# A change to a kernel

A Trainium2 kernel in raw Bass. Each change is traced through the code before it is run; then its result is given, and at the end why.

## The inputs

From the reference program:

~~~python
D_MODEL = 1024
BATCH = 1
SEQ = 256
DEPTH = 1
D_MIX = D_MODEL
D_A = D_MIX // 2
D_B = D_MIX - D_A
A_GROUPS = 8
A_GROUP_DIM = D_A // A_GROUPS
CHUNK = 128
B_HEADS = 8
HEAD_DIM = D_B // B_HEADS
DILATED_BRANCHES = ((128, 1), (512, 4), (2048, 16))
ROPE_THETA = 10000.0
D_IN = 2 * D_A + 3 * D_B
N_KEYS = 128
N_EXPERTS = N_KEYS * N_KEYS
PEER_HEADS = 8
PEER_TOPK = 16
D_KEY = 256
PEER_TOKEN_BLOCK = 128
EPS = 1e-6
DEPTH_2 = 2
CHUNK_2 = 64
QBLOCK = 128
HEAD_DIM_2 = 64
HEADS_A = 8
HEADS_B = 8
WIDTH_A = HEADS_A * HEAD_DIM_2
WIDTH_B = HEADS_B * HEAD_DIM_2
D_MIX_2 = WIDTH_A + WIDTH_B
IDX_HEADS = 8
IDX_DIM = 64
TOPK_MAX = 256
N_BUCKETS = 32
MAX_DISTANCE = 128
ALPHA = (2.0 * DEPTH_2) ** 0.25
DN_BETA = (8.0 * DEPTH_2) ** -0.25
LN_EPS = 1e-5
SPLIT_SIZES = (WIDTH_A, WIDTH_A, WIDTH_A, WIDTH_A,
               WIDTH_B, WIDTH_B, WIDTH_B, WIDTH_B,
               IDX_HEADS * IDX_DIM, IDX_DIM, IDX_HEADS)
N_IN = int(sum(SPLIT_SIZES))
def setup_inputs(seed=0):
    out = dict(first_inputs(seed))
    for name, value in second_inputs(seed + 1).items():
        if name != "x":
            out[name + "_2"] = value
    return out
def setup_inputs(seed=0):
    import zlib
    import numpy as np
    out = dict(_drawn_inputs(seed))
    spreads = {}
    factors = {'ln_v_g': 3.63,
     'ln_v_b': 3.498,
     'b_spatial': 3.227,
     'out_norm_a_g': 3.397,
     'out_norm_b_g': 3.49,
     'norm2_g': 3.085,
     'final_norm_g': 2.819,
     'rel_bias_2': 6.848}
    for name, (base, spread) in spreads.items():
        noise = np.random.default_rng([zlib.crc32(name.encode()), seed]).standard_normal(out[name].shape)
        drawn = base * np.exp(spread * noise) if base else spread * noise
        out[name] = __import__('jax').numpy.asarray(drawn.astype(out[name].dtype))
    for name, factor in factors.items():
        out[name] = (out[name] * factor).astype(out[name].dtype)
    return out
~~~

## The kernel

This version passes the check below. Parts that the changes do not touch are left out, as marked.

~~~python
import math
from contextlib import ExitStack
import numpy as np
import concourse.bass as bass
from concourse import mybir
F32 = mybir.dt.float32
F32R = mybir.dt.float32r
U32 = mybir.dt.uint32
ALU = mybir.AluOpType
ACT = mybir.ActivationFunctionType
AX = mybir.AxisListType
P = 128
T = 256
NB = T // P
# ... lines 15 to 18 left out
NK = 128
TOPK = 16
LAYERS = 2
EPS = 1e-6
LN_EPS = 1e-5
SCALE = HD ** -0.5
ALPHA = (2.0 * LAYERS) ** 0.25
BIG = 1e30
# ... lines 27 to 38 stand in the diff
SPAN = 2 * T
TABLE = NH * SPAN
def constants():
    parts = {}
    parts["ident"] = np.eye(P)
    pos = np.arange(T, dtype=np.float32)
# ... lines 45 to 50 left out
    gap = np.abs(np.arange(T)[:, None] - np.arange(T)[None, :])
    seen = (gap <= 64).astype(np.float64) + (gap % 4 == 0) + (gap % 16 == 0)
    parts["dilated"] = rows(np.where(seen > 0, np.log(np.maximum(seen, 1)), -BIG))
    parts["iota"] = np.tile(np.arange(P), (P, 1))
# ... lines 55 to 61 left out
    rel = np.arange(SPAN) - (T - 1)
# ... lines 63 to 65 left out
    hot = np.zeros((P, SPAN))
# ... lines 67 to 71 left out
    for name, a in parts.items():
        where[name] = (at, a.shape[1])
        at += a.shape[1]
    return where, np.concatenate([np.asarray(a, np.float32) for a in parts.values()], 1)
EARLY = 2 * NB * HD + NB * T + SPAN
U_IN = 0
# ... lines 78 to 89 stand in the diff
FIRST_COLUMNS = (2, 3, 4, 1, 0)
def first_plan():
    before = {3: [("relative", 0)], 10: [("turned", 0)], 11: [("scores", 0)], 13: [("exps", 0)], 15: [("probs", 0)],
              16: [("values", 0), ("center_v", 0)], 17: [("root_v", 0), ("scores", 1)], 18: [("scale_v", 0)],
              19: [("exps", 1), ("spatial", 0)]}
    steps = []
    for n in range(4 * len(FIRST_GROUPS)):
        steps += before.get(n, []) + [("unit", n)]
# ... lines 98 to 101 left out
def layer_plan():
    before = {6: [("index", 0)], 8: [("index", 1)],
              14: [("stick_z", 0)], 15: [("stick_z", 1)], 16: [("stick_exp", 0)], 17: [("stick_exp", 1)],
              18: [("stick_ln", 0)], 19: [("stick_ln", 1)],
              20: [("stick_sp", 0), ("stick_sp", 1), ("bias", 0)], 21: [("tail", 0)], 22: [("tail", 1)],
              23: [("tail_exp", 0), ("scores", 0)], 24: [("tail_exp", 1)], 25: [("exps", 0)],
              27: [("probs", 0), ("bias", 1)], 28: [("values", 0)], 29: [("scores", 1)],
              31: [("exps", 1), ("stick_values", 0)], 33: [("probs", 1)], 35: [("values", 1), ("gate_a", 0)]}
    steps, n = [], 0
    for j, name in enumerate(LAYER_GROUPS):
        for part in range(1 if name == "kI" else 4):
            steps += before.get(n, []) + [("unit", (n, j, part))]
# ... lines 114 to 119 stand in the diff
    if g < G_QUERY:
        return U_OUT + 4 * (g - G_OUT + 1)
    if g < G_LAYER:
        return U_QUERY + 4 * (g - G_QUERY + 1)
    layer, j = divmod(g - G_LAYER, G_PER_LAYER)
    return U_LAYER + layer * UNITS_PER_LAYER + (4 if j == 0 else 4 * j + 1)
def seat(h):
    return (h % 2) * (NH // 2) + h // 2
def program(nc, x, consts, cols, rows, wsT, bsT, skT, w_in, w_out, w_query, exp_u, exp_v, w2, w2_ki, w2_wi, w_out2,
            lng2, rel_bias, scratch, skewed, x_kept, out):
    where, _ = constants()
    with ExitStack() as ctx:
        sb = lambda name, shape, dt=F32: ctx.enter_context(nc.sbuf_tensor(name, shape, dt))
        psum = lambda name, shape: ctx.enter_context(nc.psum_tensor(name, shape, F32))
        sem = lambda name: ctx.enter_context(nc.semaphore(name))
        H = sb("H", [P, NK, T])
        flat = H[:, :, :].rearrange("p a b -> p (a b)")
# ... lines 137 to 139 left out
        def const(name):
            first, n = where[name]
            return cst_early[:, first:first + n] if first < EARLY else cst[:, first - EARLY:first - EARLY + n]
        ident, iota, suffix, ones = const("ident"), const("iota"), const("suffix"), const("ones")
# ... lines 144 to 147 left out
        X = sb("X", [P, NB, D])
# ... lines 149 to 153 left out
        ring = sb("ring", [P, SLOTS, UNIT])
# ... lines 155 to 161 left out
        PICKT = sb("PICKT", [P, 3, T])
        gs = sb("gs", [P, NB, 2, NH])
        Hh = sb("Hh", [P, 2, T], F32R)
        Hl = sb("Hl", [P, 2, T], F32R)
        TG = sb("TG", [P, 2, T])
        WI = sb("WI", [P, NB, NH])
        zeros = sb("zeros", [P, P])
# ... lines 169 to 182 left out
        UA = place(1024).rearrange("p (b d) -> p b d", b=NB)
        VA = place(1024).rearrange("p (b d) -> p b d", b=NB)
        ATT = place(1024).rearrange("p (b d) -> p b d", b=NB)
        VV = place(1024).rearrange("p (b d) -> p b d", b=NB)
# ... lines 187 to 196 left out
        HOT = X[:, :, :].rearrange("p b (n e) -> p b n e", e=P)
# ... lines 198 to 229 left out
        W4 = psum("W4", [P, 4, 512])
        A4 = psum("A4", [P, 4, 512])
        W8 = W4[:, :, :].rearrange("p b (c t) -> p (b c) t", c=2)
        A8 = A4[:, :, :].rearrange("p b (c t) -> p (b c) t", c=2)
        const_in = sem("const_in")
        small_in = [sem(f"small_in{n}") for n in range(4)]
        slot_in = [sem(f"slot_in{n}") for n in range(SLOTS)]
        unit_used = sem("unit_used")
        rest_in = sem("rest_in")
        x1_in, zero_hh, y_zero = sem("x1_in"), sem("zero_hh"), sem("y_zero")
        x_in, late_in, ln_in, bias_out, bias_in = sem("x_in"), sem("late_in"), sem("ln_in"), sem("bias_out"), sem("bias_in")
        wst_in = sem("wst_in")
        dve_step, act_step = sem("dve_step"), sem("act_step")
        sq_done, sqrt_done, rows_ready = sem("sq_done"), sem("sqrt_done"), sem("rows_ready")
        tr_done, tr_act, tr_dve = sem("tr_done"), sem("tr_act"), sem("tr_dve")
        grp_free = [sem("grp_free0"), sem("grp_free1")]
        vn_ready, spat_done, spat_free, a_ready = sem("vn_ready"), sem("spat_done"), sem("spat_free"), sem("a_ready")
        att_scores, att_max, att_exp, att_pT = sem("att_scores"), sem("att_max"), sem("att_exp"), sem("att_pT")
        att_ptA, att_ptD, att_pv, att_out = sem("att_ptA"), sem("att_ptD"), sem("att_pv"), sem("att_out")
        keys_done, keys_act, keys_dve = sem("keys_done"), sem("keys_act"), sem("keys_dve")
        gmax_ready, gexp_done, pick_ready, pickT_done, pickT_ready = (sem(n) for n in (
            "gmax_ready", "gexp_done", "pick_ready", "pickT_done", "pickT_ready"))
# ... lines 252 to 260 stand in the diff
        idx_done, idx_relu, idx_used, mix_ready = (sem(n) for n in ("idx_done", "idx_relu", "idx_used", "mix_ready"))
        stick_out, z_out, z_exp = sem("stick_out"), sem("z_out"), sem("z_exp")
        x_done = sem("x_done")
        zero_ready, layer_x = sem("zero_ready"), sem("layer_x")
        kept, x_saved = sem("kept"), sem("x_saved")
        hi_done, lo_done, tr_lo = sem("hi_done"), sem("lo_done"), sem("tr_lo")
        skew_out = sem("skew_out")
        wi_hi, wi_lo = sem("wi_hi"), sem("wi_lo")
        hh_done, hl_done = sem("hh_done"), sem("hl_done")
# ... lines 270 to 272 left out
        def _(sp):
            unit = [0]
            def load(src):
                u = unit[0]
                if u >= SLOTS:
                    sp.wait_ge(lo_done, u - SLOTS + 1)
                sp.dma_start(ring[:, u % SLOTS, :], src).then_inc(slot_in[u % SLOTS], 16)
                unit[0] += 1
            sp.dma_start(X[:, 0, :], x[0, 0:P, :]).then_inc(x_in, 16)
            for g in FIRST_COLUMNS:
                for j in range(4):
                    load(w_in[g, j])
            for g in range(2):
                for j in range(4):
                    load(w_out[g, j])
# ... lines 288 to 310 stand in the diff
                load(w2[layer, 0, 0]), load(w2[layer, 0, 1]), load(w2[layer, 0, 2]), load(w2[layer, 0, 3])
                load(w2_ki[layer])
                for g in range(1, 9):
                    for j in range(4):
                        load(w2[layer, g, j])
                for g in range(2):
                    for j in range(4):
                        load(w_out2[layer, g, j])
            for tb in range(NB):
                sp.wait_ge(layer_x, NB * (LAYERS - 1) + tb + 1)
                sp.dma_start(out[0, tb * P:(tb + 1) * P, :], X[:, tb, :]).then_inc(x_done, 16)
            sp.wait_ge(x_done, 16 * NB)
        @block.gpsimd
        def _(pool):
            pool.memset(zeros[:], 0.0).then_inc(zero_ready, 1)
# ... lines 326 to 329 left out
            def split_low(u):
                slot = u % SLOTS
                pool.wait_ge(hi_done, u + 1)
                pool.tensor_tensor(ringl[:, slot, :], ring[:, slot, :], ringh[:, slot, :].bitcast(F32), ALU.subtract)\
                    .then_inc(lo_done, 1)
            for u in range(U_PEER1):
# ... lines 336 to 349 left out
                if u == 4 * SLOTS:
                    pool.wait_ge(bias_out, 16)
                    pool.dma_start(bass.AP(skewed.tensor, 0, [[TABLE + 1, P], [1, TABLE]]),
                                   bass.AP(scratch.tensor, 0, [[0, P], [1, TABLE]])).then_inc(skew_out, 16)
                if u == SLOTS:
                    pool.wait_ge(wi_hi, 1)
# ... lines 356 to 368 stand in the diff
            pool.dma_start(FG, rows[:, 1024:2048]).then_inc(ln_in, 16)
            pool.dma_start(LNW, lng2[0]).then_inc(ln_in, 16)
            for u in range(U_LAYER, U_LAYER + SLOTS):
                split_low(u)
            pool.wait_ge(y_added, NB)
            pool.wait_ge(skew_out, 16)
            pool.dma_start(BT, bass.AP(skewed.tensor, T - P - 1, [[TABLE, P], [SPAN, NH], [1, 3 * P]])).then_inc(bias_in, 16)
            for u in range(U_LAYER + SLOTS, U_LAYER + UNITS_PER_LAYER):
                split_low(u)
            for u in range(U_LAYER + UNITS_PER_LAYER, U_LAYER + UNITS_PER_LAYER + SLOTS):
# ... lines 379 to 381 left out
            for u in range(U_LAYER + UNITS_PER_LAYER + SLOTS, U_LAYER + 2 * UNITS_PER_LAYER):
                split_low(u)
        @block.tensor
        def _(pe):
            unit = [0]
            grp = [0]
            def used(ins):
                ins.then_inc(unit_used, 1)
                unit[0] += 1
            def arrived():
                u = unit[0]
                pe.wait_ge(lo_done, u + 1)
# ... lines 394 to 407 left out
            def unit_rows(b0, j):
# ... lines 409 to 416 left out
                pe.wait_ge(lo_done, u + 1)
# ... lines 418 to 422 left out
            def unit_cols(b0, j):
# ... lines 424 to 433 left out
                pe.wait_ge(lo_done, u + 1)
# ... lines 435 to 536 left out
            def up_part(slot, dst, chunks):
                for k in chunks:
                    f = slice(k * P, (k + 1) * P)
                    last = product(dst, (ringh[:, slot, f], ringl[:, slot, f]), (XTh[:, k, :], XTl[:, k, :]),
                                   k == 0, k == KC - 1)
                return last
            def up(slot, bank):
                up_part(slot, W4[:, bank, 0:T], range(KC)).then_inc(unit_used, 1)
            def down(slot, part, final=False):
                for m in range(KC):
                    f = slice(m * P, (m + 1) * P)
                    last = product(A8[:, m, :], (ringh[:, slot, f], ringl[:, slot, f]), (Hh[:, part, :], Hl[:, part, :]),
                                   False, final and m % 2 == 1)
                last.then_inc(unit_used, 1)
            def ahead(i, s):
                pe.wait_ge(lo_done, SLOTS * i + (U_PEER1 + s + 1))
                pe.wait_ge(u_gelu, SLOTS * i + (s + 1))
                up((U_PEER1 + s) % SLOTS, s)
            with pe.Fori(0, U_AHEAD // SLOTS - 1) as i:
                for s in range(SLOTS):
                    ahead(i, s)
            pe.wait_ge(pick_ready, NB)
            for a in range(3):
                for tb in range(NB):
                    last = pe.transpose(A8[:, a, tb * P:(tb + 1) * P], PICK[:, a, tb, :], ident)
            last.then_inc(pickT_done, 1)
            for s in range(SLOTS):
# ... lines 564 to 619 stand in the diff
                    last = pe.transpose(W4[:, 2 * tb + m // 4, (m % 4) * P:(m % 4 + 1) * P], YT[:, m, tb * P:(tb + 1) * P],
                                        ident)
            last.then_inc(y_back, 1)
            unit[0] = U_LAYER
            grp[0] = G_LAYER
            for layer in range(LAYERS):
# ... lines 626 to 633 left out
                for step, arg in layer_plan():
                    r = NB * (layer + 1) + (arg if step in ("scores", "probs", "values") else 0)
                    keys = P * (arg + 1) if step in ("index", "scores") else 0
                    if step == "unit":
                        n, j, part = arg
# ... lines 639 to 741 left out
        def _(act):
# ... lines 743 to 748 left out
            def rms(tb, src, junk, width, slot):
                step(act.activation(junk, src, ACT.Square, accum_out=stat[:, tb, slot:slot + 1]))
                step(act.activation(stat[:, tb, slot + 1:slot + 2], stat[:, tb, slot:slot + 1], ACT.Copy,
                                    scale=1.0 / width, bias=EPS))
# ... lines 753 to 765 left out
            def transposed_high(n, g):
                for c in range(KC):
                    act.wait_ge(tr_done, KC // 2 * n + c // 2 + 1)
                    scale = 1.0 if g is None else gain[:, g, c:c + 1]
                    act.activation(XTh[:, c, :], W8[:, c, :], ACT.Copy, scale=scale).then_inc(tr_act, 1)
            act.dma_start(X[:, 1, :], x[0, P:T, :]).then_inc(x1_in, 16)
# ... lines 772 to 780 left out
            act.activation(w_idx2[:, :, 0, :], w_idx.rearrange("p (c n) -> p c n", n=NH), ACT.Copy).then_inc(wi_hi, 1)
            for step_name, arg in first_plan():
                if step_name == "unit":
                    split_high(U_IN + arg + SLOTS)
                elif step_name == "relative":
                    act.wait_ge(rel_done, 1)
                    act.activation(relrow[0:NH, :], A4[0:NH, 3, :], ACT.Copy).then_inc(rel_out, 1)
                elif step_name == "out" and FIRST_GROUPS[arg] not in "qk":
                    dst, f = {"v": (VV, ACT.Copy), "v_a": (VA, ACT.Gelu_apprx_tanh), "u_a": (UA, ACT.Gelu_apprx_tanh)}[
                        FIRST_GROUPS[arg]]
                    act.wait_ge(unit_used, units_through(arg))
                    for tb in range(NB):
                        act.activation(dst[:, tb, :], A4[:, 2 * (arg % 2) + tb, :], f).then_inc(grp_free[arg % 2], 1)
                elif step_name == "turned":
                    for b in range(2):
                        act.wait_ge(tr_done, 4 + b + 1)
                        act.activation(QKT[:, 2 * b:2 * b + 2, :], W8[:, 2 * b:2 * b + 2, :], ACT.Copy).then_inc(tr_act, 1)
# ... lines 798 to 803 left out
                elif step_name == "probs":
# ... lines 805 to 807 left out
                    act.activation(PT[:, 0:4, :, :].rearrange("p h k t -> p (h k t)"),
                                   W4[:, 0:2, :].rearrange("p a b -> p (a b)"), ACT.Copy).then_inc(att_ptA, 1)
# ... lines 810 to 839 left out
            for tb in range(NB):
                act.wait_ge(keys_done, tb + 1)
                act.activation(SS[:, tb, 0:8, :].rearrange("p n k -> p (n k)"),
                               (W4, A4)[tb][:, 0:2, :].rearrange("p a b -> p (a b)"), ACT.Copy).then_inc(keys_act, 1)
            act.nop().then_inc(u_gelu, SLOTS)
            step(act.activation(primer[:, 0:1], zeros[:, 0:1], ACT.Gelu_apprx_tanh))
            def ahead(i, s):
                slot = (U_PEER1 + s) % SLOTS
                act.wait_ge(unit_used, SLOTS * i + (U_PEER1 + s + 1))
                act.wait_ge(slot_in[slot], 16 * i + 16 * ((U_PEER1 + s) // SLOTS + 2))
                act.activation(ringh[:, slot, :], ring[:, slot, :], ACT.Copy).then_inc(hi_done, 1)
                act.activation(H[:, bass.ds(SLOTS * i + s, 1), :].rearrange("p a t -> p (a t)"), W4[:, s, 0:T],
                               ACT.Gelu_apprx_tanh).then_inc(u_gelu, 1)
            with act.Fori(0, BEFORE_PICKS // SLOTS) as i:
                for s in range(SLOTS):
                    ahead(i, s)
            for tb in range(NB):
                act.wait_ge(gmax_ready, tb + 1)
                act.activation(PICK[:, 2, tb, :], PICK[:, 2, tb, :], ACT.Exp).then_inc(gexp_done, 1)
            for s in range(SLOTS):
                ahead(BEFORE_PICKS // SLOTS, s)
# ... lines 861 to 878 stand in the diff
            act.wait_ge(x_saved, 16)
            act.wait_ge(rest_in, 16)
            def next_high(unit, slot_count, slot):
                act.wait_ge(unit_used, unit)
# ... lines 883 to 942 stand in the diff
                act.wait_ge(y_added, tb + 1)
                rms(tb, X[:, tb, :], MIX[:, tb, :], D, 0)
            split_high(U_LAYER + SLOTS)
            for layer in range(LAYERS):
                g0 = G_LAYER + G_PER_LAYER * layer
                transposed_high(4 + 2 * layer, None)
                destination = {"qI": QIT, "qA": QAT, "kA": KAT, "qB": QBT, "kB": KBT,
                               "vA": VAT, "gA": GAT, "vB": VBT, "gB": GBT}
                for step_name, arg in layer_plan():
                    r = NB * (layer + 1) + (arg if step_name in ("exps", "probs") else 0)
                    if step_name == "unit":
                        split_high(U_LAYER + UNITS_PER_LAYER * layer + arg[0] + SLOTS)
                    elif step_name == "out":
                        name, g = LAYER_GROUPS[arg], g0 + arg
                        act.wait_ge(unit_used, units_through(g))
                        if name == "kI":
                            act.activation(KIT, A4[:, 2 * (g % 2), 0:T], ACT.Copy).then_inc(grp_free[g % 2], 1)
# ... lines 960 to 964 left out
                        else:
                            for tb in range(NB):
                                act.activation(destination[name][:, tb, :], A4[:, 2 * (g % 2) + tb, :],
                                               ACT.Silu if name[0] == "g" else ACT.Copy).then_inc(grp_free[g % 2], 1)
                    elif step_name == "index":
# ... lines 970 to 975 left out
                        act.activation(SM[:, :, 0:keys], W8[:, :, 0:keys], ACT.Relu).then_inc(idx_relu, 1)
# ... lines 977 to 980 left out
                    elif step_name == "stick_ln":
                        act.wait_ge(z_exp, 2 * layer + arg + 1)
                        hs = slice(4 * arg, 4 * arg + 4)
                        act.activation(EA[:, hs, :], EA[:, hs, :], ACT.Ln, bias=1.0).then_inc(z_ln, 1)
# ... lines 985 to 995 left out
                    elif step_name == "probs":
                        act.wait_ge(att_pT, r + 1)
                        act.wait_ge(att_pv, r)
                        act.activation(PT[:, 0:4, 0:arg + 1, :].rearrange("p h k t -> p h (k t)"),
                                       W8[:, 0:4, 0:P * (arg + 1)], ACT.Copy).then_inc(att_ptA, 1)
# ... lines 1001 to 1008 left out
        def _(dve):
# ... lines 1010 to 1020 left out
            def transposed_low(n, g):
                for c in range(KC):
                    dve.wait_ge(tr_act, high_seen[0] + 2 * (c // 2) + 2)
                    scale = 1.0 if g is None else gain[:, g, c:c + 1]
# ... lines 1025 to 1030 left out
            for tb in range(NB):
                r = inverse_root(tb, 0)
                dve.tensor_scalar(XN[:, tb, :], X[:, tb, :], r, None, ALU.mult).then_inc(rows_ready, 1)
            dve.wait_ge(small_in[1], 16)
            transposed_low(0, 0)
            for step_name, arg in first_plan():
                if step_name == "out" and FIRST_GROUPS[arg] in "qk":
                    dve.wait_ge(small_in[0], 16)
                    dve.wait_ge(unit_used, units_through(arg))
                    for tb in range(NB):
                        src = A4[:, 2 * (arg % 2) + tb, :].rearrange("p (h e c) -> p h e c", h=NH, e=2)
# ... lines 1042 to 1096 left out
                elif step_name == "scale_v":
                    for tb in range(NB):
# ... lines 1099 to 1101 left out
                        dve.scalar_tensor_tensor(out=VA[:, tb, :], in0=VA[:, tb, :], scalar=stat[:, tb, 10:11], in1=LVB,
                                                 op0=ALU.mult, op1=ALU.add).then_inc(vn_ready, 1)
                elif step_name == "spatial":
                    dve.wait_ge(small_in[3], 16)
                    for tb in range(NB):
                        dve.wait_ge(spat_done, 1)
                        dve.tensor_tensor(VA[:, tb, :].rearrange("p (g c) -> p g c", g=NH),
                                          W4[:, 2:4, :].rearrange("p b (g t c) -> p t (b g) c", g=4, t=NB)[:, tb, :, :],
                                          bias_s[:, :].unsqueeze(2).broadcast_to([P, NH, HD]), ALU.add).then_inc(spat_free, 1)
                elif step_name == "gating":
                    dve.wait_ge(spat_free, NB)
                    dve.wait_ge(grp_free[0], 2 * 3)
                    for tb in range(NB):
                        dve.tensor_tensor(VA[:, tb, :], VA[:, tb, :], UA[:, tb, :], ALU.mult).then_inc(a_ready, 1)
# ... lines 1116 to 1120 left out
            for tb in range(NB):
                r = inverse_root(tb, 6)
                dve.tensor_scalar(MIX[:, tb, 512:1024], ATT[:, tb, :], r, None, ALU.mult).then_inc(rows_ready, 1)
            transposed_low(2, 2)
            for g in (G_OUT, G_OUT + 1):
                dve.wait_ge(unit_used, units_through(g))
# ... lines 1127 to 1132 left out
            dve.nop().then_inc(kept, NB)
            for tb in range(NB):
                r = inverse_root(tb, 0)
                dve.tensor_scalar(XN[:, tb, :], X[:, tb, :], r, None, ALU.mult).then_inc(rows_ready, 1)
            transposed_low(3, 1)
            for n in range(4):
                g = G_QUERY + n
                dve.wait_ge(unit_used, units_through(g))
                dve.tensor_copy(QT[:, 4 * n + 2:4 * n + 4, :], A8[:, 4 * (g % 2) + 2:4 * (g % 2) + 4, :])\
                    .then_inc(grp_free[g % 2], 1)
            for tb in range(NB):
                dve.wait_ge(keys_done, tb + 1)
                dve.tensor_copy(SS[:, tb, 8:16, :].rearrange("p n k -> p (n k)"),
                                (W4, A4)[tb][:, 2:4, :].rearrange("p a b -> p (a b)")).then_inc(keys_dve, 1)
# ... lines 1147 to 1164 left out
            for tb in range(NB):
# ... lines 1166 to 1174 left out
                dve.tensor_tensor(PICK[:, 2, tb, :].rearrange("p (h k) -> p h k", h=NH), SC[:, tb, :, :],
                                  SC[:, tb, :, 0:1].broadcast_to([P, NH, TOPK]), ALU.subtract).then_inc(gmax_ready, 1)
# ... lines 1177 to 1180 left out
                for a in range(2):
                    eq = EQ[:, tb, :].rearrange("p (h k j) -> p h k j", h=NH, k=TOPK)
                    step(dve.tensor_tensor(eq, CF[:, a, tb, :, :].unsqueeze(3).broadcast_to([P, NH, TOPK, TOPK]),
                                           iota[:, 0:TOPK].unsqueeze(1).unsqueeze(1).broadcast_to([P, NH, TOPK, TOPK]),
                                           ALU.is_equal))
                    step(dve.tensor_tensor(eq, eq, idx[:, :, a, :].unsqueeze(2).broadcast_to([P, NH, TOPK, TOPK]), ALU.mult))
                    step(dve.tensor_reduce(PICK[:, a, tb, :], eq.rearrange("p h k j -> p (h k) j"), AX.X, ALU.add))
            for tb in range(NB):
                dve.wait_ge(gexp_done, tb + 1)
                gk = PICK[:, 2, tb, :].rearrange("p (h k) -> p h k", h=NH)
                step(dve.tensor_reduce(gs[:, tb, 0, :], gk, AX.X, ALU.add))
                step(dve.reciprocal(gs[:, tb, 1, :], gs[:, tb, 0, :]))
                dve.tensor_tensor(gk, gk, gs[:, tb, 1, :].unsqueeze(2).broadcast_to([P, NH, TOPK]), ALU.mult)\
# ... lines 1194 to 1237 stand in the diff
                    .then_inc(lo_done, 1)
            def column_low(col, part):
# ... lines 1240 to 1272 stand in the diff
            dve.wait_ge(x_in, 32)
            for tb in range(NB):
                dve.tensor_tensor(X[:, tb, :], X[:, tb, :], W4[:, 2 * tb:2 * tb + 2, :].rearrange("p a b -> p (a b)"), ALU.add)\
                    .then_inc(y_added, 1)
            dve.wait_ge(ln_in, 32)
            for tb in range(NB):
                r = inverse_root(tb, 0)
                dve.scalar_tensor_tensor(out=X[:, tb, :], in0=X[:, tb, :], scalar=r, in1=FG, op0=ALU.mult, op1=ALU.mult)\
                    .then_inc(rows_ready, 1)
            for layer in range(LAYERS):
                g0 = G_LAYER + G_PER_LAYER * layer
                transposed_low(4 + 2 * layer, None)
                for step_name, arg in layer_plan():
                    r = NB * (layer + 1) + (arg if step_name in ("scores", "probs", "values") else 0)
                    keys = P * (arg + 1) if step_name in ("index", "bias", "scores", "probs") else 0
                    if step_name == "out" and LAYER_GROUPS[arg] == "kI":
                        g = g0 + arg
                        dve.wait_ge(unit_used, units_through(g))
# ... lines 1291 to 1294 left out
                    elif step_name == "index":
# ... lines 1296 to 1303 left out
                        dve.nop().then_inc(idx_used, 1)
                        for k in range(N_PICK):
                            src, dst = sco[:, (k + 1) % 2, :], sco[:, k % 2, :]
# ... lines 1307 to 1310 left out
                    elif step_name == "stick_z":
                        hs = slice(4 * arg, 4 * arg + 4)
                        dve.wait_ge(z_done, 2 * layer + arg + 1)
                        dve.scalar_tensor_tensor(out=Z[:, hs, :], in0=W4[:, :, 0:3 * P], scalar=SCALE,
                                                 in1=const("strict").unsqueeze(1).broadcast_to([P, 4, 3 * P]),
                                                 op0=ALU.mult, op1=ALU.add).then_inc(z_out, 1)
# ... lines 1317 to 1319 left out
                        dve.scalar_tensor_tensor(out=EA[:, hs, :], in0=Z[:, hs, :], scalar=-1.0, in1=Z[:, hs, :],
                                                 op0=ALU.mult, op1=ALU.min).then_inc(z_ready, 1)
# ... lines 1322 to 1326 left out
                    elif step_name == "tail":
                        hs = slice(4 * arg, 4 * arg + 4)
                        dve.wait_ge(tail_done, 2 * layer + arg + 1)
                        dve.tensor_tensor(Z[:, hs, :], Z[:, hs, :], W4[:, :, 0:3 * P], ALU.subtract).then_inc(tail_sub, 1)
# ... lines 1331 to 1349 left out
                    elif step_name == "values":
# ... lines 1351 to 1354 left out
                        dve.tensor_tensor(MIX[:, arg, 512:1024].rearrange(by_head, e=2, c=HD),
                                          W4[:, 0, :].rearrange(by_head, e=2, c=HD),
                                          rsum[:, :].rearrange("p (e m) -> p m e", e=2).unsqueeze(3)
                                          .broadcast_to([P, NH // 2, 2, HD]), ALU.mult).then_inc(att_out, 1)
                    elif step_name == "stick_values":
                        dve.wait_ge(stick_done, layer + 1)
                        for tb in range(NB):
                            dve.tensor_copy(MIX[:, tb, 0:512], W4[:, tb, :]).then_inc(stick_out, 1)
# ... lines 1363 to 1444 left out
~~~

## The check

Each version is built for the chip and then run in the instruction-level simulator with its race detector on. The run must end, and the outputs must be finite and agree with the reference within bounds. A version can fail by a data race, a semaphore race, a deadlock, NaN or inf, wrong values, a read of memory that it has not written, or a refusal by the build. The simulator fills memory that was never written with NaN and refuses most reads of bytes that still belong to an earlier tile.

## Change 1, to the kernel above

~~~diff
--- before.py
+++ after.py
@@ -27,12 +27,12 @@
 GONE = 3e38
 SLOTS = 3
 UNIT = 1024
-U_AHEAD = 42
+U_AHEAD = 66
 BEFORE_PICKS = U_AHEAD - 2 * SLOTS
 QUADS = T // 4
-QSTEP = 16
-HELD = 3 * (QUADS // QSTEP)
-SOLO = 12
+AMID = NK - U_AHEAD
+FIRST_AMID = QUADS - AMID
+DOWN_TURNS = 20
 IDX_TOPK = 64
 N_PICK = IDX_TOPK // 8
 BUCKETS = 32
@@ -78,12 +78,9 @@
 U_OUT = U_IN + 20
 U_QUERY = U_OUT + 8
 U_PEER1 = U_QUERY + 16
-U_HELD = U_PEER1 + U_AHEAD
-U_SOLO = U_HELD + HELD
-U_STEPS = U_SOLO + SOLO
-STEPS = NK - U_AHEAD - HELD - SOLO
-U_TAIL = U_STEPS + 3 * STEPS
-U_LAYER = U_TAIL + NK - 2 * STEPS
+U_AMID = U_PEER1 + U_AHEAD
+U_DOWN = U_PEER1 + NK
+U_LAYER = U_DOWN + NK
 UNITS_PER_LAYER = 9 * 4 + 1 + 8
 G_OUT, G_QUERY, G_LAYER, G_PER_LAYER = 5, 7, 11, 12
 FIRST_GROUPS = ["q", "k", "v", "v_a", "u_a"]
@@ -114,6 +111,8 @@
             n += 1
         steps.append(("out", j))
     return steps + [("gate_b", 0)]
+def finished_before(quad):
+    return max(0, quad - FIRST_AMID - 1)
 def units_through(g):
     if g < G_OUT:
         return U_IN + 4 * (g + 1)
@@ -252,9 +251,8 @@
         u_gelu = sem("u_gelu")
         hot_ready, gate_done, gate_act, gate_dve = sem("hot_ready"), sem("gate_done"), sem("gate_act"), sem("gate_dve")
         hot_act, hot_abs = sem("hot_act"), sem("hot_abs")
-        held_up, held_gelu, held_used = sem("held_up"), sem("held_gelu"), sem("held_used")
-        tg_ready, h_final, y_out, y_back, y_added = (sem(n) for n in (
-            "tg_ready", "h_final", "y_out", "y_back", "y_added"))
+        col_done = sem("col_done")
+        h_final, y_out, y_back, y_added = (sem(n) for n in ("h_final", "y_out", "y_back", "y_added"))
         rel_done, rel_out = sem("rel_done"), sem("rel_out")
         z_done, z_ready, z_ln, sp_ready, tail_done, tail_sub, stick_exp, stick_done = (sem(n) for n in (
             "z_done", "z_ready", "z_ln", "sp_ready", "tail_done", "tail_sub", "stick_exp", "stick_done"))
@@ -288,23 +286,23 @@
             for g in range(4):
                 for j in range(4):
                     load(w_query[g, j])
-            with sp.Fori(0, (U_AHEAD + HELD + SOLO) // SLOTS) as i:
+            with sp.Fori(0, NK // SLOTS) as i:
                 for s in range(SLOTS):
                     slot = (U_PEER1 + s) % SLOTS
                     sp.wait_ge(lo_done, SLOTS * i + (U_PEER1 + s - SLOTS + 1))
                     sp.dma_start(ring[:, slot, :], exp_u[bass.ds(SLOTS * i + s, 1)].rearrange("a p n -> (a p) n"))\
                         .then_inc(slot_in[slot], 16)
-            with sp.Fori(0, STEPS) as i:
-                for part in range(3):
-                    slot = (U_STEPS + part) % SLOTS
-                    sp.wait_ge(lo_done, 3 * i + (U_STEPS + part - SLOTS + 1))
-                    if part == 0:
-                        src = exp_u[bass.ds(i + (U_AHEAD + HELD + SOLO), 1)].rearrange("a p n -> (a p) n")
-                    else:
-                        src = exp_v[:, bass.ds(2 * i + (part - 1), 1), :].rearrange("p a n -> p (a n)")
-                    sp.dma_start(ring[:, slot, :], src).then_inc(slot_in[slot], 16)
-            unit[0] = U_TAIL
-            for col in range(2 * STEPS, NK):
+            unit[0] = U_PEER1 + NK // SLOTS * SLOTS
+            for col in range(NK // SLOTS * SLOTS, NK):
+                load(exp_u[col])
+            with sp.Fori(0, NK // SLOTS) as i:
+                for s in range(SLOTS):
+                    slot = (U_DOWN + s) % SLOTS
+                    sp.wait_ge(lo_done, SLOTS * i + (U_DOWN + s - SLOTS + 1))
+                    sp.dma_start(ring[:, slot, :], exp_v[:, bass.ds(SLOTS * i + s, 1), :].rearrange("p a n -> p (a n)"))\
+                        .then_inc(slot_in[slot], 16)
+            unit[0] = U_DOWN + NK // SLOTS * SLOTS
+            for col in range(NK // SLOTS * SLOTS, NK):
                 load(exp_v[:, col, :])
             unit[0] = U_LAYER
             for layer in range(LAYERS):
@@ -356,13 +354,13 @@
                     pool.tensor_tensor(w_idx2[:, :, 1, :], w_idx.rearrange("p (c n) -> p c n", n=NH),
                                        w_idx2[:, :, 0, :].bitcast(F32), ALU.subtract)\
                         .then_inc(wi_lo, 1)
-            with pool.Fori(0, (U_AHEAD + HELD) // SLOTS) as i:
+            with pool.Fori(0, NK // SLOTS) as i:
                 for s in range(SLOTS):
                     slot = (U_PEER1 + s) % SLOTS
                     pool.wait_ge(hi_done, SLOTS * i + (U_PEER1 + s + 1))
                     pool.tensor_tensor(ringl[:, slot, :], ring[:, slot, :], ringh[:, slot, :].bitcast(F32), ALU.subtract)\
                         .then_inc(lo_done, 1)
-            for u in range(U_SOLO, U_SOLO + SLOTS):
+            for u in range(U_PEER1 + NK // SLOTS * SLOTS, U_DOWN + SLOTS):
                 split_low(u)
             pool.wait_ge(lo_done, U_LAYER)
             pool.wait_ge(unit_used, U_LAYER)
@@ -564,56 +562,34 @@
                 ahead(U_AHEAD // SLOTS - 1, s)
             pe.wait_ge(u_gelu, SLOTS + U_AHEAD)
             pe.wait_ge(pickT_ready, 1)
-            def gates(i):
-                for q in range(QSTEP):
-                    s = q % 2
-                    pe.wait_ge(hot_ready, QSTEP * i + (q + 1))
-                    pe.wait_ge(hot_act, QSTEP * i + (q + 1))
-                    pe.wait_ge(gate_act, QSTEP * i + (q + 1))
-                    pe.wait_ge(gate_dve, QSTEP * i + (q + 1))
-                    for n in range(4):
-                        last = pe.matmul(W4[:, s, n * NK:(n + 1) * NK], HOT[:, 0, 4 * s + n, :],
-                                         HOT[:, 1, 4 * s + n, :], start=True, stop=True)
-                    last.then_inc(gate_done, 1)
-                    col, part = divmod(q, 4)
-                    if col == 3:
-                        continue
-                    if part == 0:
-                        pe.wait_ge(lo_done, 3 * i + (U_HELD + col + 1))
-                    dst = A8[:, bass.ds(2 * i + col, 1), :] if col < 2 else W8[:, bass.ds(i + 4, 1), :]
-                    last = up_part((U_HELD + col) % SLOTS, dst.rearrange("p a t -> p (a t)"), (2 * part, 2 * part + 1))
-                    if part == 3:
-                        last.then_inc(unit_used, 1)
-            with pe.Fori(0, QUADS // QSTEP) as i:
-                gates(i)
-            pe.nop().then_inc(held_up, 1)
-            pe.wait_ge(gate_act, 2 + QUADS)
-            pe.wait_ge(gate_dve, 2 + QUADS)
-            with pe.Fori(0, SOLO // 6) as i:
-                for n in range(6):
-                    pe.wait_ge(lo_done, 6 * i + (U_SOLO + n + 1))
-                    pe.wait_ge(tg_ready, 6 * i + (n + 1))
-                    up((U_SOLO + n) % SLOTS, n % 2)
-            pe.wait_ge(h_final, U_AHEAD + HELD)
+            for q in range(QUADS):
+                pe.wait_ge(hot_ready, q + 1)
+                pe.wait_ge(hot_act, q + 1)
+                pe.wait_ge(gate_act, q + 1)
+                pe.wait_ge(gate_dve, q + 1)
+                for n in range(4):
+                    last = pe.matmul(W4[:, q % 2, n * NK:(n + 1) * NK], HOT[:, 0, 4 * (q % 2) + n, :],
+                                     HOT[:, 1, 4 * (q % 2) + n, :], start=True, stop=True)
+                last.then_inc(gate_done, 1)
+                if q >= FIRST_AMID:
+                    j = q - FIRST_AMID
+                    pe.wait_ge(lo_done, U_AMID + j + 1)
+                    pe.wait_ge(u_gelu, SLOTS + U_AHEAD + max(j - 1, 0))
+                    up((U_AMID + j) % SLOTS, 2 + j % 2)
             pe.wait_ge(zero_hh, 1)
             for b in range(4):
                 last = pe.matmul(A4[:, b, :], Hh[:, 0, 0:P], XTh[:, 2 * b:2 * b + 2, :].rearrange("p c t -> p (c t)"),
                                  start=True, stop=False, skip_group_check=True)
             last.then_inc(y_zero, 1)
-            with pe.Fori(0, STEPS // 2) as i:
-                for s in range(2):
-                    for part in range(3):
-                        pe.wait_ge(lo_done, 6 * i + (U_STEPS + 3 * s + part + 1))
-                        if part == 0:
-                            pe.wait_ge(tg_ready, 2 * i + (SOLO + s + 1))
-                            up(U_STEPS % SLOTS, s)
-                        else:
-                            pe.wait_ge(hl_done, 4 * i + (2 * s + part))
-                            down((U_STEPS + part) % SLOTS, part - 1)
-            for n in range(NK - 2 * STEPS):
-                pe.wait_ge(lo_done, U_TAIL + n + 1)
-                pe.wait_ge(hl_done, 2 * STEPS + n + 1)
-                down((U_TAIL + n) % SLOTS, n % 2, n == NK - 2 * STEPS - 1)
+            with pe.Fori(0, DOWN_TURNS) as i:
+                for n in range(6):
+                    pe.wait_ge(lo_done, 6 * i + (U_DOWN + n + 1))
+                    pe.wait_ge(hl_done, 6 * i + (n + 1))
+                    down((U_DOWN + n) % SLOTS, n % 2)
+            for n in range(6 * DOWN_TURNS, NK):
+                pe.wait_ge(lo_done, U_DOWN + n + 1)
+                pe.wait_ge(hl_done, n + 1)
+                down((U_DOWN + n) % SLOTS, n % 2, n == NK - 1)
             pe.wait_ge(y_out, 2)
             for tb in range(NB):
                 for m in range(KC):
@@ -861,18 +837,20 @@
             act.wait_ge(pickT_done, 1)
             act.activation(PICKT[:].rearrange("p a t -> p (a t)"), A8[:, 0:3, :].rearrange("p a t -> p (a t)"), ACT.Copy)\
                 .then_inc(pickT_ready, 1)
-            def second_hots(first, s, quad):
+            def second_hots(quad):
+                s = quad % 2
                 for n in range(2, 4):
-                    last = act.activation(HOT[:, 1, 4 * s + n, :], iota, ACT.Abs, scale=-1.0,
-                                          bias=PICKT[:, 1, bass.ds(first + n, 1)])
+                    tt = 4 * quad + n
+                    last = act.activation(HOT[:, 1, 4 * s + n, :], iota, ACT.Abs, scale=-1.0, bias=PICKT[:, 1, tt:tt + 1])
                 last.then_inc(hot_abs, 1)
                 act.wait_ge(hot_abs, quad + 1)
                 hot = HOT[:, 1, 4 * s + 2:4 * s + 4, :]
                 act.activation(hot, hot, ACT.Relu, scale=-1.0, bias=1.0).then_inc(hot_act, 1)
-            def copy_gates(first, s, quad):
+            def copy_gates(quad):
+                c = U_AHEAD + finished_before(quad)
                 act.wait_ge(gate_dve, quad + 3)
-                act.activation(H[:, U_AHEAD:NK, bass.ds(first, 4)],
-                               W4[:, s, :].rearrange("p (t e) -> p e t", t=4)[:, U_AHEAD:NK, :],
+                act.activation(H[:, c:NK, 4 * quad:4 * quad + 4],
+                               W4[:, quad % 2, :].rearrange("p (t e) -> p e t", t=4)[:, c:NK, :],
                                ACT.Copy).then_inc(gate_act, 1)
             act.nop().then_inc(gate_act, 2)
             act.wait_ge(pickT_ready, 1)
@@ -883,60 +861,47 @@
                 act.wait_ge(slot_in[slot], slot_count)
                 act.activation(ringh[:, slot, :], ring[:, slot, :], ACT.Copy).then_inc(hi_done, 1)
             ahead(BEFORE_PICKS // SLOTS + 1, 0)
-            second_hots(0, 0, 0)
+            second_hots(0)
             ahead(BEFORE_PICKS // SLOTS + 1, 1)
-            second_hots(4, 1, 1)
+            second_hots(1)
             ahead(BEFORE_PICKS // SLOTS + 1, 2)
-            def gates(i, last_turn):
-                for q in range(QSTEP):
-                    first = 4 * QSTEP * i + 4 * q
-                    act.wait_ge(gate_done, QSTEP * i + (q + 1))
-                    if not last_turn or q < QSTEP - 2:
-                        second_hots(first + 8, q % 2, QSTEP * i + (q + 2))
-                    copy_gates(first, q % 2, QSTEP * i + q)
-                    if q in (4, 8, 12):
-                        u = U_HELD + q // 4 - 1
-                        next_high(3 * i + (u + 1), 16 * i + 16 * (u // SLOTS + 2), u % SLOTS)
-            with act.Fori(0, QUADS // QSTEP - 1) as i:
-                gates(i, False)
-            gates(QUADS // QSTEP - 1, True)
+            act.activation(Hh[:, 0, 0:P], zeros[:, :], ACT.Copy).then_inc(zero_hh, 1)
+            for q in range(QUADS):
+                act.wait_ge(gate_done, q + 1)
+                if q + 2 < QUADS:
+                    second_hots(q + 2)
+                copy_gates(q)
+                if q >= FIRST_AMID:
+                    j = q - FIRST_AMID
+                    act.wait_ge(unit_used, U_AMID + j + 1)
+                    if j >= 2:
+                        act.wait_ge(col_done, j - 1)
+                    act.activation(TG[:, j % 2, :], W4[:, 2 + j % 2, 0:T], ACT.Gelu_apprx_tanh).then_inc(u_gelu, 1)
+                    u = U_AMID + j + SLOTS
+                    next_high(u - SLOTS + 1, 16 * (u // SLOTS + 1), u % SLOTS)
             act.dma_start(X[:], x_kept.rearrange("(b p) d -> p b d", p=P)).then_inc(x_in, 16)
-            act.activation(Hh[:, 0, 0:P], zeros[:, :], ACT.Copy).then_inc(zero_hh, 1)
-            act.wait_ge(held_up, 1)
-            for b in range(HELD // 2):
-                bank = A4[:, b, :] if b < 4 else W4[:, b - 2, :]
-                act.activation(bank, bank, ACT.Gelu_apprx_tanh).then_inc(held_gelu, 1)
             def column_high(col, part):
                 act.wait_ge(h_final, col + 1)
                 act.activation(Hh[:, part, :], H[:, bass.ds(col, 1), :].rearrange("p a t -> p (a t)"), ACT.Copy)\
                     .then_inc(hh_done, 1)
-            with act.Fori(0, SOLO // 6) as i:
-                for n in range(6):
-                    u = U_SOLO + n
-                    next_high(6 * i + (u + 1), 32 * i + 16 * (u // SLOTS + 2), u % SLOTS)
-                    act.wait_ge(h_final, 6 * i + (U_AHEAD + HELD + n - 1))
-                    act.activation(TG[:, n % 2, :], W4[:, n % 2, 0:T], ACT.Gelu_apprx_tanh).then_inc(tg_ready, 1)
             act.wait_ge(y_zero, 1)
             column_high(0, 0)
             column_high(1, 1)
-            with act.Fori(0, STEPS // 2) as i:
-                for s in range(2):
-                    for part in range(3):
-                        u = U_STEPS + 3 * s + part
-                        next_high(6 * i + (u + 1), 32 * i + 16 * (u // SLOTS + 2), u % SLOTS)
-                        if part == 0:
-                            act.wait_ge(h_final, 2 * i + (U_AHEAD + HELD + SOLO + s - 1))
-                            act.activation(TG[:, s, :], W4[:, s, 0:T], ACT.Gelu_apprx_tanh).then_inc(tg_ready, 1)
-                        else:
-                            column_high(4 * i + (2 * s + part + 1), part - 1)
-            for n in range(NK - 2 * STEPS):
-                if n == NK - 2 * STEPS - 1:
-                    act.wait_ge(unit_used, U_LAYER)
+            with act.Fori(0, DOWN_TURNS) as i:
+                for n in range(6):
+                    u = U_DOWN + n + SLOTS
+                    act.wait_ge(unit_used, 6 * i + (U_DOWN + n + 1))
+                    column_high(6 * i + (n + 2), n % 2)
+                    next_high(6 * i + (U_DOWN + n + 1), 32 * i + 16 * (u // SLOTS + 1), u % SLOTS)
+            for n in range(6 * DOWN_TURNS, NK):
+                u = U_DOWN + n + SLOTS
+                act.wait_ge(unit_used, U_DOWN + n + 1)
+                if n == NK - 1:
                     act.activation(YT[:, 0:4, :], A8[:, 0:4, :], ACT.Copy).then_inc(y_out, 1)
-                if n < NK - 2 * STEPS - 1:
-                    next_high(U_TAIL + n + 1, 16 * ((U_TAIL + n) // SLOTS + 2), (U_TAIL + n) % SLOTS)
-                if 2 * STEPS + n + 2 < NK:
-                    column_high(2 * STEPS + n + 2, n % 2)
+                if n + 2 < NK:
+                    column_high(n + 2, n % 2)
+                if n < NK - 1:
+                    next_high(U_DOWN + n + 1, 16 * (u // SLOTS + 1), u % SLOTS)
             split[0] = U_LAYER + SLOTS - 1
             step(act.activation(primer[:, 0:1], zeros[:, 0:1], ACT.Sqrt))
             for tb in range(NB):
@@ -1194,44 +1159,45 @@
                     .then_inc(pick_ready, 1)
             dve.wait_ge(pickT_ready, 1)
             dve.nop().then_inc(gate_dve, 2)
-            def hots(first, s):
+            def hots(quad):
+                first, s = 4 * quad, quad % 2
                 for n in range(4):
-                    tt = bass.ds(first + n, 1)
+                    tt = slice(first + n, first + n + 1)
                     dve.tensor_scalar(HOT[:, 0, 4 * s + n, :], iota, PICKT[:, 0, tt], PICKT[:, 2, tt],
                                       ALU.is_equal, ALU.mult)
                 dve.tensor_tensor(HOT[:, 1, 4 * s:4 * s + 2, :], iota.unsqueeze(1).broadcast_to([P, 2, P]),
-                                  PICKT[:, 1, bass.ds(first, 2)].unsqueeze(2).broadcast_to([P, 2, P]), ALU.is_equal)\
+                                  PICKT[:, 1, first:first + 2].unsqueeze(2).broadcast_to([P, 2, P]), ALU.is_equal)\
                     .then_inc(hot_ready, 1)
-            def apply_gates(first, s):
-                h = H[:, 0:U_AHEAD, bass.ds(first, 4)]
-                dve.tensor_tensor(h, W4[:, s, :].rearrange("p (t e) -> p e t", t=4)[:, 0:U_AHEAD, :], h, ALU.mult)\
+            def apply_gates(quad):
+                c = U_AHEAD + finished_before(quad)
+                h = H[:, 0:c, 4 * quad:4 * quad + 4]
+                dve.tensor_tensor(h, W4[:, quad % 2, :].rearrange("p (t e) -> p e t", t=4)[:, 0:c, :], h, ALU.mult)\
                     .then_inc(gate_dve, 1)
+            def finish_amid(j):
+                col, gated = U_AHEAD + j, 4 * min(FIRST_AMID + j + 2, QUADS)
+                dve.wait_ge(u_gelu, SLOTS + U_AHEAD + j + 1)
+                dve.wait_ge(gate_act, 2 + gated // 4)
+                last = dve.tensor_tensor(H[:, col, 0:gated], H[:, col, 0:gated], TG[:, j % 2, 0:gated], ALU.mult)
+                if gated < T:
+                    last = dve.tensor_copy(H[:, col, gated:T], TG[:, j % 2, gated:T])
+                last.then_inc(col_done, 1)
             dve.wait_ge(x_saved, 16)
-            hots(0, 0)
-            hots(4, 1)
+            hots(0)
+            hots(1)
             dve.wait_ge(u_gelu, SLOTS + U_AHEAD)
-            def gates(i, last_turn):
-                for q in range(QSTEP):
-                    first = 4 * QSTEP * i + 4 * q
-                    dve.wait_ge(gate_done, QSTEP * i + (q + 1))
-                    apply_gates(first, q % 2)
-                    if not last_turn or q < QSTEP - 2:
-                        hots(first + 8, q % 2)
-            with dve.Fori(0, QUADS // QSTEP - 1) as i:
-                gates(i, False)
-            gates(QUADS // QSTEP - 1, True)
+            for q in range(QUADS):
+                dve.wait_ge(gate_done, q + 1)
+                apply_gates(q)
+                if q + 2 < QUADS:
+                    hots(q + 2)
+                if q > FIRST_AMID:
+                    finish_amid(q - FIRST_AMID - 1)
             dve.wait_ge(gate_dve, 2 + QUADS)
-            dve.wait_ge(gate_act, 2 + QUADS)
-            dve.nop().then_inc(tg_ready, 2)
-            for b in range(HELD // 2):
-                dve.wait_ge(held_gelu, b + 1)
-                if b < 4:
-                    h, bank = H[:, U_AHEAD + 3 * b:U_AHEAD + 3 * b + 2, :], A8[:, 2 * b:2 * b + 2, :]
-                else:
-                    h, bank = H[:, U_AHEAD + 6 * (b - 4) + 2:U_AHEAD + 6 * (b - 4) + 6:3, :], W8[:, 2 * b - 4:2 * b - 2, :]
-                dve.tensor_tensor(h, h, bank, ALU.mult).then_inc(held_used, 1)
-            dve.wait_ge(held_used, HELD // 2)
-            dve.nop().then_inc(h_final, U_AHEAD + HELD)
+            dve.wait_ge(col_done, AMID - 1)
+            dve.nop().then_inc(h_final, NK - 1)
+            finish_amid(AMID - 1)
+            dve.wait_ge(col_done, AMID)
+            dve.nop().then_inc(h_final, 1)
             def next_low(unit, slot):
                 dve.wait_ge(hi_done, unit)
                 dve.tensor_tensor(ringl[:, slot, :], ring[:, slot, :], ringh[:, slot, :].bitcast(F32), ALU.subtract)\
@@ -1240,33 +1206,20 @@
                 dve.wait_ge(hh_done, col + 1)
                 dve.tensor_tensor(Hl[:, part, :], H[:, bass.ds(col, 1), :].rearrange("p a t -> p (a t)"),
                                   Hh[:, part, :].bitcast(F32), ALU.subtract).then_inc(hl_done, 1)
-            dve.wait_ge(lo_done, U_SOLO + SLOTS)
-            def finish_column(col, s):
-                h = H[:, bass.ds(col, 1), :].rearrange("p a t -> p (a t)")
-                dve.tensor_tensor(h, h, TG[:, s, :], ALU.mult).then_inc(h_final, 1)
-            with dve.Fori(0, SOLO // 6) as i:
-                for n in range(6):
-                    next_low(6 * i + (U_SOLO + SLOTS + n + 1), (U_SOLO + n) % SLOTS)
-                    dve.wait_ge(tg_ready, 6 * i + (n + 3))
-                    finish_column(6 * i + (U_AHEAD + HELD + n), n % 2)
+            dve.wait_ge(lo_done, U_DOWN + SLOTS)
             column_low(0, 0)
             column_low(1, 1)
-            with dve.Fori(0, STEPS // 2) as i:
-                for s in range(2):
-                    for part in range(3):
-                        u = U_STEPS + SLOTS + 3 * s + part
-                        next_low(6 * i + (u + 1), u % SLOTS)
-                        if part == 0:
-                            dve.wait_ge(tg_ready, 2 * i + (SOLO + s + 3))
-                            finish_column(2 * i + (U_AHEAD + HELD + SOLO + s), s)
-                        else:
-                            column_low(4 * i + (2 * s + part + 1), part - 1)
-            for n in range(NK - 2 * STEPS):
-                u = U_TAIL + n + SLOTS
+            with dve.Fori(0, DOWN_TURNS) as i:
+                for n in range(6):
+                    u = U_DOWN + n + SLOTS
+                    column_low(6 * i + (n + 2), n % 2)
+                    next_low(6 * i + (u + 1), u % SLOTS)
+            for n in range(6 * DOWN_TURNS, NK):
+                u = U_DOWN + n + SLOTS
+                if n + 2 < NK:
+                    column_low(n + 2, n % 2)
                 if u < U_LAYER:
                     next_low(u + 1, u % SLOTS)
-                if 2 * STEPS + n + 2 < NK:
-                    column_low(2 * STEPS + n + 2, n % 2)
             dve.wait_ge(unit_used, U_LAYER)
             dve.tensor_copy(YT[:, 4:8, :], A8[:, 4:8, :]).then_inc(y_out, 1)
             dve.wait_ge(y_back, 1)
~~~

### Trace

1. The hunks in order.
- Constants: U_AHEAD 42 to 66; AMID = 62, FIRST_AMID = 2, DOWN_TURNS = 20.
- Units: U_PEER1 = 44, U_AMID = 110, U_DOWN = 172, U_LAYER = 300.
- `finished_before` is new. Semaphores: `col_done` added; `held_up`, `held_gelu`, `held_used`, `tg_ready` removed.
- sync: all 128 `exp_u` units, then all 128 `exp_v` units through the 3-slot `ring`.
- gpsimd: low halves up to unit U_DOWN + 2.
- tensor: gates in W4 banks 0/1, `up` of column 66+j in W4 banks 2/3, then only `down` into A8.
- scalar: `second_hots`, `copy_gates` with a moving column bound, gelu into TG, `next_high`, then column splits.
- vector: `hots`, `apply_gates` with a moving bound, `finish_amid` on H and TG, then low halves.

2. Loads. The first sync loop makes 42 trips over units 44..169, then `load` takes 170 and 171. The second makes 42 trips over 172..297, then 298 and 299. Each waits `lo_done` for the unit three earlier (u - 2): at unit 172, `U_DOWN + 0 - 3 + 1` = 170, which is unit 169 split. `unit[0]` is set to 170, then 298, then 300. All agree with U_LAYER = 300.

3. Gpsimd. Its loop covers units 44..169 and the tail `range(170, 175)` covers 170..174. The vector engine waits `lo_done` 175 before its first `next_low`, so the two incrementers of `lo_done` do not interleave there. Vector handles u = 175..299, and gpsimd resumes after `wait_ge(lo_done, U_LAYER)`. This handover closes.

4. Ahead phase. The scalar engine runs i = 0..19, then 20, then i = 21 in three pieces. Its last unit is 109, and it splits up to unit 112, the first three AMID units. `u_gelu` ends at 3 + 66 = 69, which tensor awaits before gates. W4 banks 0..2 are therefore drained before bank reuse.

5. Gate banks. Gate q waits `gate_act` and `gate_dve` at q+1. With the initial 2, q+1 means quad q-2 is consumed by both engines. `copy_gates(q)` waits `gate_dve` q+3, so scalar reads the bank after vector finishes with it. The skill's PSUM page says any two engines on one bank and quadrant collide; these waits separate them.

6. Up banks. For j = q-2, `u_gelu` at 69 + max(j-1, 0) covers gelu j-2, the previous reader of bank 2 + j%2. Scalar waits `unit_used` 110+j+1 before reading it. For j = 61 the bank is 3 and the wait is 172. `next_high` there takes u = 174 with slot count 16*59, correct for the 59th load of slot 0.

7. TG. Gelu j waits `col_done` j-1 for j >= 2, which is finish j-2, the last reader of that half. Could this deadlock? Scalar in turn q waits for finish q-4, which vector issues in turn q-1, needing gelu q-4 and copy q-1, both already behind scalar in its order. It closes.

8. Column bounds. In turn q both engines use c = 66 + max(0, q-3). Vector has by then finished columns j = 0..q-4, so c is the first unfinished one. `finish_amid(q-3)` has `gated` = 4*(q+1) and waits `gate_act` 2+q+1, so the copied gates of quads 0..q are there. Later tokens receive plain TG and are to be multiplied by the following `apply_gates`. The arithmetic is right: every token gets its gate once.

9. Is that following read ordered? Turn q = 3 ends with `finish_amid(0)`, whose second operation is `dve.tensor_copy(H[:, col, gated:T], TG[:, j % 2, gated:T])`: col = 66, tokens 16..255. It increments `col_done` to 1. Turn q = 4 begins with `dve.wait_ge(gate_done, q + 1)`, value 5, then `apply_gates(4)`: c = 66 + 1 = 67, so `h = H[:, 0:67, 16:20]`, which includes column 66, tokens 16..19. That reads and rewrites bytes the preceding vector instruction wrote. No vector wait on `col_done` stands in the loop; the first is `dve.wait_ge(col_done, AMID - 1)` after it.

10. Could `gate_done` 5 imply the copy transitively? Gate 4 on tensor waits `hot_ready` 5 and `gate_dve` 5, from vector turns 2 and earlier. `hot_act` 5 comes from scalar turn 2 and `gate_act` 5 from copy 2. Tensor's preceding `up` for j = 1 waits `u_gelu` 69 and `lo_done` 112, from the ahead-phase split of unit 111. None of these follows `finish_amid(0)` of vector turn 3. At q = 30, finish 27 sets `col_done` to 28, and `apply_gates(31)` needs column 93, tokens 124..127. Gate 31's chain goes back through tensor's `up` of j = 28, with `u_gelu` 96: gelu 26, which waited only `col_done` 25. The last turn is alike: finish 60 is issued in turn 63 with `gated` = 256, so it has no tail, but finish 59 in turn 62 writes tokens 252..255 and `apply_gates(63)` reads them. So the edge is missing in every turn from 4 to 63.

11. Does the engine's queue supply the order? The skill's VectorE page says that DRAIN does not make a same-engine read-after-write safe, and reports stale tails when a `tensor_copy` read a tile just written. `gate_done` is a sequencer wait, not an intervening datapath operation. The kernel itself treats such pairs as needing a semaphore: `dve.wait_ge(spat_free, NB)` precedes the in-place VA product, and scalar waits `hot_abs` before its in-place Relu. The pair in step 9 is thus unordered.

12. Remaining places. `finish_amid`'s own two operations touch disjoint tokens. In the down phase, `column_high(6i+n+2)` waits `unit_used` 172+6i+n+1, so that half of Hh is free; `column_low` waits `hh_done`. `h_final` reaches 127, then 128 after `col_done` 62, enough for column 127. Scalar's last `next_high` is unit 301, matching `split[0]` = 302. The early zero fill of Hh is awaited through `zero_hh` before `y_zero`. No second fault emerges.

13. Weighing. Waits, unit counts and bounds work out, so no hang or wrong count is expected. The missing `col_done` wait between `finish_amid(q-3)` and `apply_gates(q+1)` holds on every schedule and first arises in turn 4. The race detector should report this read and write of H as unordered, ahead of any effect on values.

Verdict before the run: it fails with a data race (chance of passing: 10 in 100).

### Result

The version failed with a data race.

~~~text
RaceCondition: Single-core race (core 0)
READ(H) without proper synchronization with prior op WRITE(H) which is DVE instruction #400, but this READ is only synchronized with DVE instructions through #393.
Prior Instruction I-9230 : DVE TensorCopy out=[dt.float32@H_set+16912:[[32768, 128], [1, 240]]] in=[dt.float32@TG_set+16:[[512, 128], [1, 240]]]  update:S[col_done]++1
Current Instruction I-9232 : DVE TensorTensor wait:S[gate_done]>=5 out=[dt.float32@H_set+16:[[32768, 128], [256, 67], [1, 4]]] in=[dt.float32@W4_set:[[2048, 128], [1, 67], [128, 4]], dt.float32@H_set+16:[[32768, 128], [256, 67], [1, 4]]] op=AluOpType.mult  update:S[gate_dve]++1
~~~

## Trying a fix

Step 9 found it. I-9230 is the `tensor_copy` of `finish_amid(0)`: offset 16912 is 66 * 256 + 16, 240 tokens. I-9232 is `apply_gates(4)`, 67 columns from token 16, waiting only `gate_done` 5. A wait on `col_done` at `finished_before(q)` is missing.

~~~diff
--- before.py
+++ after.py
@@ -1188,4 +1188,6 @@
             for q in range(QUADS):
                 dve.wait_ge(gate_done, q + 1)
+                if finished_before(q) > 0:
+                    dve.wait_ge(col_done, finished_before(q))
                 apply_gates(q)
                 if q + 2 < QUADS:
~~~

Turn q reads columns up to 66 + `finished_before(q)` - 1, whose last writer is `finish_amid(q - 4)`; that call raises `col_done` to q - 3, exactly the awaited value, from turn 4 to 63. The increments precede the wait on the same engine, so no cycle arises. The printed counts of the down phase also agree. The remaining risk is a second fault hidden so far in the later phases or in a left-out line. Chance of passing: 83 in 100.

The patched version passed the check.

The pass confirms that the race is gone and that no second fault shows in the simulator; the patched version was not run on a chip. The patch cures the fault: it orders the read after exactly the columns that it takes in, and leaves turns 0 to 3 without the wait. It gives up only the overlap of `apply_gates(q)` with the end of `finish_amid(q - 4)`, and every part of the change stays.

## Why change 1 failed

The rule, in line with the Trainium skill's VectorE page: a Vector instruction that reads bytes an earlier Vector instruction wrote needs a semaphore wait or an explicit drain; queue order does not supply it. Before the change the bound in `apply_gates` was fixed at `U_AHEAD`. Those columns came from the scalar engine and were covered by the wait on `u_gelu`, and each quad took its own tokens.

Harm on a chip is unclear (not run). The page measured stale data at the end of a just-written tile, and the just-finished column comes last among the reader's columns, and the four tokens read from it are among the first that `tensor_copy` writes.

The trace in hindsight. Step 9 decided it: it names the pair of instructions that the message prints. Step 10 properly excluded a transitive order, and the message's "only synchronized with DVE instructions through #393" agrees. Recounted, `u_gelu` 96 covers gelu 0..26, finish 59 leaves tokens 252..255, and turns 4 to 63 all lack the edge.

The failing run settles turn 4 only; the pass of the patched version supports the other counts in the simulator. Step 12's match to `split[0]` leans on a helper whose body is left out.

To carry over. When a slice bound on the Vector engine grows to include columns that the same engine has just finished, check for a wait on those columns' completion semaphore, or an explicit drain, before the next instruction that reads them; a wait on another semaphore also counts if its value can be reached only after that write, or a later compute instruction of the same engine, has completed.
